# A change to a kernel

A Trainium2 kernel in raw Bass. Each change is traced through the code before it is run; then its result is given, and at the end why.

## The inputs

From the reference program:

~~~python
D_MODEL = 1024
BATCH = 1
SEQ = 256
DEPTH = 2
CHUNK = 64
N_A_LAYERS = DEPTH // 2
N_B_LAYERS = DEPTH - N_A_LAYERS
MIX_WIDTH = D_MODEL
MEM_TOKENS = 256
MEM_HEADS = 4
MEM_WIDTH = D_MODEL // 4
MEM_HEAD_DIM = MEM_WIDTH // MEM_HEADS
A_WIDTH = MIX_WIDTH - MEM_WIDTH
A_HEADS = 4
A_HEAD_DIM = A_WIDTH // A_HEADS
A_CONV = 4
B_HEAD_DIM = 64
B_HEADS = A_WIDTH // B_HEAD_DIM
B_WIDTH = B_HEADS * B_HEAD_DIM
BAND_CHUNKS = 9
BAND = BAND_CHUNKS * CHUNK
KV_PAD = BAND - CHUNK
MAX_REL = 128
REL_SIZE = MAX_REL + CHUNK
D_FF = ((8 * D_MODEL // 3 + 127) // 128) * 128
FFN_CONV = 3
A_IN = 4 * A_WIDTH + 2 * A_HEADS + MEM_WIDTH
B_IN = B_WIDTH + MEM_WIDTH
EPS = 1e-6
D_FF_2 = 2816
N_NORMS = 6
HEAD_DIM = 64
CONV_CH = 512
CONV_K = 31
SWA_HQ = 8
SWA_HKV = 2
SWA_G = SWA_HQ // SWA_HKV
WINDOW = 128
BLK = 128
FOX_H = 16
AB_IN = 2 * CONV_CH + SWA_HQ * HEAD_DIM + 2 * SWA_HKV * HEAD_DIM
AB_OUT = CONV_CH + SWA_HQ * HEAD_DIM
FOX_IN = 3 * FOX_H * HEAD_DIM + FOX_H
NEG = -1e30
def setup_inputs(seed=0):
    out = dict(first_inputs(seed))
    for name, value in second_inputs(seed + 1).items():
        if name != "x":
            out[name + "_2"] = value
    return out
def setup_inputs(seed=0):
    import zlib
    import numpy as np
    out = dict(_drawn_inputs(seed))
    spreads = {}
    factors = {'a_conv_b': 5.126, 'ffn_conv_b': 3.146, 'conv_ln_b_2': 3.628}
    for name, (base, spread) in spreads.items():
        noise = np.random.default_rng([zlib.crc32(name.encode()), seed]).standard_normal(out[name].shape)
        drawn = base * np.exp(spread * noise) if base else spread * noise
        out[name] = __import__('jax').numpy.asarray(drawn.astype(out[name].dtype))
    for name, factor in factors.items():
        out[name] = (out[name] * factor).astype(out[name].dtype)
    return out
~~~

## The kernel

This version passes the check below. Parts that the changes do not touch are left out, as marked.

~~~python
from contextlib import ExitStack
import concourse.bass as bass
from concourse import mybir
F32 = mybir.dt.float32
F32R = mybir.dt.float32r
BF16 = mybir.dt.bfloat16
ALU = mybir.AluOpType
ACT = mybir.ActivationFunctionType
AXX = mybir.AxisListType.X
P = 128
D = 1024
NCH = D // P
SEQ = 256
NTB = SEQ // P
HALF = 512
RING = 10
# ... lines 17 to 22 left out
FCH = DFF // P
A_WIDTH = 768
A_HEADS = 4
A_DH = A_WIDTH // A_HEADS
ACH = A_WIDTH // P
VA = A_DH + 1
DH = 64
# ... lines 30 to 34 left out
CONV_K = 31
# ... lines 36 to 38 left out
XW = 4 * (QUADS - 1) + SEQ
# ... lines 40 to 43 left out
CAUSAL = 3 * P
# ... lines 45 to 76 left out
ORDER = ["M0", "M1", "GQ", "VO0", "VO1", "VO2"] + [("ffn", 0)] + \
        ["VA", "VB"] + [("ffn", 1)] + [("ffn", 2)] + ["ABQ", "ABK", "GU0", "GU1"] + [("ffn", 3)] + [("ffn", 4)] + \
        ["FV0", "FVB", "FVA"] + [("ffn", 5)]
GI = {name: n for n, name in enumerate(ORDER)}
TI = {name: n for n, name in enumerate(g for g in ORDER if g not in
                                       ("VO0", "VO1", "VO2", "VA", "VB", "GU0", "GU1", "FVB", "FVA", "FV0"))}
OUT = {"a": (34, [6, 7, 0, 1, 2, 3, 4, 5], 2), "band": (128, [6, 7, 0, 1, 2, 3, 4, 5], 4),
       "swa": (282, [4, 5, 6, 7, 0, 1, 2, 3], 4), "fox": (446, [0, 1, 2, 3, 4, 5, 6, 7], 4)}
EVENTS = ["a", 0, "band", 1, 2, "swa", 3, 4, "fox", 5]
EV = {name: n for n, name in enumerate(EVENTS)}
POST = 4
FINAL = EV[1]
FREED = {}
# ... lines 90 to 123 left out
C_MIX, C_FFN, C_KV, C_FINAL, C_ACW, C_ACB, C_AHG = 0, 16, 32, 40, 48, 96, 108
C_NG2, C_LNG, C_LNB = 128, 224, 228
C_FCW = [256, 384]
C_FCB = [256 + 66, 384 + 66]
C_CW, C_CB = 512, 636
NORMS = {"a": (1, 1, 0, C_MIX), 0: (2, 2, 1, C_FFN), "kv": (3, 3, 2, C_KV), "band": (3, 4, 2, C_MIX + 8), "kv2": (3, 5, 2, C_KV),
# ... lines 130 to 155 left out
def build(nc, x, mem, norm_mix_g, norm_ffn_g, a_w_in, a_gate_b, a_conv_w, a_conv_b, a_head_g, a_w_out,
# ... lines 157 to 161 left out
    with ctx:
        def sb(name, shape, dt=F32):
            return ctx.enter_context(nc.sbuf_tensor(name, shape, dt))
        def sem(name):
            return ctx.enter_context(nc.semaphore(name))
        w_hi = sb("w_hi", [P, RING, SLOTE], F32R)
        with nc.sbuf_tensor("raw", [P, RING, SLOTE], F32) as raw:
# ... lines 169 to 172 left out
        with nc.sbuf_tensor("tk", [P, NTB, HALF], F32) as tk:
            pass
        hid_even = sb("hid_even", [P, 2, 2, SEQ], F32R)
        with nc.sbuf_tensor("stack_b", [P, 2 * HALF], F32) as stack_b:
# ... lines 177 to 179 left out
        with nc.sbuf_tensor("post_g", [P, D], F32) as post_g:
# ... lines 181 to 190 left out
        ident = sb("ident", [P, P])
# ... lines 192 to 210 left out
        emm = sb("emm", [P, NTB, A_HEADS])
        small = sb("small", [P, 2, 12])
        tap_w = sb("tap_w", [P, CCH, 4, QUADS])
        fold = sb("fold", [P, GRP])
# ... lines 215 to 220 stand in the diff
        with nc.sbuf_tensor("rowf", [P, CAUSAL], F32R) as rowf:
            pass
        misc = sb("misc", [P, 4 * CAUSAL])
        with nc.sbuf_tensor("aux", [P, B_HEADS * CAUSAL], F32) as aux:
# ... lines 225 to 232 left out
        e_sb = [aux[:, 3072:3072 + CAUSAL], aux[:, 3072 + CAUSAL:3840],
                tk[:, 0, 0:CAUSAL], tk[:, 1, 0:CAUSAL]]
# ... lines 235 to 276 left out
        conv_gate = [cv[:, 2 + b, :] for b in range(NTB)]
# ... lines 278 to 281 left out
        def act_part(part, c, b):
            return act_parts[:, part, c, b * P:(b + 1) * P]
# ... lines 284 to 303 left out
        def slot_size(t):
            return 4 * NARROW if t in NARROW_SLOTS else 2 * HALF
        two = [ctx.enter_context(nc.psum_tensor(f"two{j}", [P, 1024], F32)) for j in range(4)]
        bank = [two[j // 2][:, j % 2 * 512:(j % 2 + 1) * 512] for j in range(8)]
# ... lines 308 to 314 left out
        pj, tb, st = bank[4:6], bank[6:8], bank[3]
        num_at = [bank[6], bank[2], bank[6], bank[7]]
        def hm_turned(b, c):
            return (tb if c >= 3 else pj)[b][:, c % 3 * P:(c % 3 + 1) * P]
        place, before = {}, {}
        for phase, ways in WAYS.items():
            for n, way in enumerate(ways):
                earlier = [k for k in range(n) if ways[k] == way]
                place[PAIR0[phase] + n] = two[way]
                before[PAIR0[phase] + n] = PAIR0[phase] + earlier[-1] + 1 if earlier else 0
        landed = [sem(f"landed{r}") for r in range(RING)]
        hi_done = sem("hi_done")
        lo_done = sem("lo_done")
        w_tm = sem("w_tm")
        w_dn = sem("w_dn")
        pj_full = [sem(f"pj_full{b}") for b in range(NTB)]
        pj_free = [sem(f"pj_free{b}") for b in range(NTB)]
        t_full = [sem(f"t_full{b}") for b in range(NTB)]
# ... lines 333 to 335 left out
        ah = sem("ah")
        al = sem("al")
# ... lines 338 to 434 left out
        cv_var = sem("cv_var")
        cv_std = sem("cv_std")
        cv_z = sem("cv_z")
        cv_silu = sem("cv_silu")
# ... lines 439 to 444 stand in the diff
        stored = sem("stored")
        block = ctx.enter_context(nc.Block())
        def cols(c0, c=0, n=1):
            return par[:, c0 + c:c0 + c + n]
        @block.sync
        def _(sp):
            def slot_free(t):
                if t < RING:
                    return
                kind, n = FREED[t - RING]
                sp.wait_ge({"tm": w_tm, "pj": pj_full[1], "gu": gu_full, "fp": fp_full, "dn": w_dn, "acc": acc_full}[kind], n)
# ... lines 456 to 469 left out
            def ffn(f, w_gate, g0, w_up, u0, w_down, between=None):
                gv, uv = by_rows(w_gate), by_rows(w_up)
                for i in range(4):
                    t = FFN_AT[f] + i
                    slot_free(t)
                    dst = raw[:, t % RING, 0:2 * HALF].rearrange("p (k n) -> p k n", k=2)
                    sp.dma_start(dst[:, :, 0:FW], gv[:, 2 * i:2 * i + 2, g0:g0 + FW]).then_inc(landed[t % RING], 16)
                    sp.dma_start(dst[:, :, FW:2 * FW], uv[:, 2 * i:2 * i + 2, u0:u0 + FW]).then_inc(landed[t % RING], 16)
# ... lines 478 to 493 left out
            for half in range(2):
                sp.dma_start(mem_tok[:, 0, half * HALF:(half + 1) * HALF],
                             mem[0, 0:P, half * HALF:(half + 1) * HALF]).then_inc(mem_in[half], 16)
# ... lines 497 to 525 left out
            def load_relb(h):
                sp.wait_ge(acc_full, 4 * EV["a"] + 4)
# ... lines 528 to 546 left out
            for j in range(2):
                for i in range(4):
                    t = GROUPS[f"GU{j}"][0] + i
                    slot_free(t)
                    dst = raw[:, t % RING, 0:2 * HALF].rearrange("p (k n) -> p k n", k=2)
# ... lines 552 to 571 left out
            for b in range(NTB):
                for half in range(2):
                    sp.wait_ge(x_upd, 4 * EV[5] + 2 * b + half + 1)
                    sp.dma_start(out[0, b * P:(b + 1) * P, half * HALF:(half + 1) * HALF],
                                 x_tok[:, b, half * HALF:(half + 1) * HALF]).then_inc(stored, 16)
            sp.wait_ge(stored, 16 * 4)
        @block.gpsimd
        def _(pool):
            nc.gpsimd.memset(eps[:, 0:1], EPS)
            nc.gpsimd.memset(eps[:, 1:2], 4 * EPS)
            nc.gpsimd.memset(ident[:, :], 0.0).then_inc(ident_ready, 1)
# ... lines 583 to 638 left out
            pool.wait_ge(acc_full, 4 * EV["band"] + 4)
# ... lines 640 to 680 left out
            pool.wait_ge(w_dn, FREED[OUT["swa"][0] + 1][1])
# ... lines 682 to 686 left out
        def _(act):
            split = [0]
            def splits(upto):
                while split[0] <= min(upto, SLOTS - 1):
                    t = split[0]
                    act.wait_ge(landed[t % RING], LANDED[t])
                    n = slot_size(t)
                    nc.scalar.copy(w_hi[:, t % RING, 0:n], raw[:, t % RING, 0:n]).then_inc(hi_done, 1)
                    split[0] += 1
            def fetch_table(function):
                nc.scalar.activation(fetch[:, :], eps[:, 0:1], function)
            def moment_x(ni, b):
# ... lines 699 to 706 left out
                nc.scalar.activation(ssx[:, b:b + 1], ssx[:, b:b + 1], ACT.Sqrt, bias=eps[:, 0:1], scale=1.0 / D).then_inc(std_x, 1)
            def moment_h0(e, b):
                p, scale = e - POST, (1.0 if EVENTS[e] in OUT else 4.0) / D
                bias = eps[:, 0:1] if EVENTS[e] in OUT else eps[:, 1:2]
                act.wait_ge(acc_full, 4 * e + 2 * b + 1)
                gain = 1.0 if EVENTS[e] in OUT else rx[:, b:b + 1]
                nc.scalar.activation(junk[:, 0:HALF], acc[b][0], ACT.Square, scale=gain, accum_out=ssh[:, b, 0:1]).then_inc(sq_h, 1)
                act.wait_ge(sq_h, 4 * p + 2 * b + 1)
                nc.scalar.activation(msh[:, b:b + 1], ssh[:, b, 0:1], ACT.Identity, bias=bias, scale=scale).then_inc(sum_h, 1)
            def moment_h1(e, b):
                p, scale = e - POST, (1.0 if EVENTS[e] in OUT else 4.0) / D
                gain = 1.0 if EVENTS[e] in OUT else rx[:, b:b + 1]
                act.wait_ge(acc_full, 4 * e + 2 * b + 2)
                nc.scalar.activation(junk[:, HALF:D], acc[b][1], ACT.Square, scale=gain, accum_out=ssh[:, b, 1:2]).then_inc(sq_h, 1)
                act.wait_ge(sq_h, 4 * p + 2 * b + 2)
                act.wait_ge(sum_h, 2 * p + b + 1)
                nc.scalar.activation(msh[:, b:b + 1], ssh[:, b, 1:2], ACT.Sqrt, bias=msh[:, b:b + 1], scale=scale).then_inc(std_h, 1)
            def normed_hi(key, b, between=None):
                idx, inst, ni, col = NORMS[key]
                alone = b == 0 and ahead(idx)
                for c in range(NCH):
# ... lines 728 to 733 left out
                    nc.scalar.activation(act_part(0, c, b), x_turned(idx, b, c), ACT.Copy, scale=cols(col, c)).then_inc(ah, 1)
            def arrive(e, key, table, tail=True):
                first = OUT[EVENTS[e]][0] + NCH if EVENTS[e] in OUT else FFN_AT[EVENTS[e]] + 6 * STEPS
                ni = NORMS[key][2]
                fetch_table(ACT.Sqrt)
                def second_block():
                    if e >= POST:
                        moment_h1(e, 1)
                    if e == FINAL:
                        moment_x(N_FINAL, 1)
                if e >= POST:
                    moment_h0(e, 0)
                    moment_h1(e, 0)
                    moment_h0(e, 1)
                if e == FINAL:
                    moment_x(N_FINAL, 0)
                normed_hi(key, 0, second_block)
                splits(first + 3)
                moment_x(ni, 0)
                normed_hi(key, 1)
                if not tail:
                    return
                moment_x(ni, 1)
                splits(first + 5)
                if table:
                    fetch_table(table)
            def rx_ready(key, b):
                act.wait_ge(rx_done, 2 * NORMS[key][2] + b + 1)
            def whole(name, b):
                act.wait_ge(pj_full[b], GI[name] + 1)
            def ffn(f, conv):
                first = FFN_AT[f]
                def silu(b):
                    whole(("ffn", f), b)
                    rx_ready(f, b)
                    nc.scalar.activation(gate_t[b], pj[b][:, 0:FW], ACT.Silu, scale=rx[:, b:b + 1]).then_inc(ff_ga[b], 1)
# ... lines 770 to 772 left out
                def take(b):
# ... lines 774 to 776 left out
                    nc.scalar.copy(gu_t[b][:, FW:2 * FW], pj[b][:, FW:2 * FW]).then_inc(pj_free[b], 1)
# ... lines 778 to 799 left out
                for s in range(1, STEPS):
# ... lines 801 to 806 left out
                    if conv:
                        if n > 1:
                            act.wait_ge(ff_act, n - 1)
                        for k in range(2):
                            c = 2 * s + k
                            ins = nc.scalar.activation(gate_cv_all[:, k, :], gate_all[:, k, :], ACT.Identity,
                                                       bias=cols(C_FCB[f], c), scale=cols(C_FCW[f] + 2 * FCH, c))
# ... lines 814 to 825 left out
                    if s == LAST:
                        act.wait_ge(w_dn, FREED[down_slots(f, LAST - 2) + 1][1])
# ... lines 828 to 835 left out
            def turned(name, dst, b, n):
                act.wait_ge(t_full[b], TI[name] + 1)
                nc.scalar.copy(dst, tb[b][:, 0:n * P].rearrange("p (k t) -> p k t", k=n)).then_inc(t_free[b], 1)
            def exps(phase, n):
                kind, h, _ = PAIRS[phase][n]
                g = PAIR0[phase] + n
                sm = small[:, g % 2, :]
                act.wait_ge(h_max, g + 1)
                if g >= 2:
                    act.wait_ge(h_pt, g - 1)
                for half in range(2):
                    src = place[g][:, half * 512:] if kind.startswith("mem") else \
                        (s_band if kind == "band" else s_sb)[:, g % 2, half * CAUSAL:]
                    for b, (lo, hi) in enumerate(cuts(kind)):
                        c = 2 * half + b
                        ins = nc.scalar.activation(p_sb[:, g % 2, half * 512 + lo:half * 512 + hi], src[:, lo:hi], ACT.Exp,
                                                   bias=sm[:, c:c + 1], scale=DH ** -0.5, accum_out=sm[:, 4 + c:5 + c])
                if kind == "swa":
                    ins = nc.scalar.activation(sm[:, 8:12], sm[:, 8:12], ACT.Exp)
                ins.then_inc(h_exp, 1)
            def pt_copy(phase, n):
                kind, _, _ = PAIRS[phase][n]
                g, w = PAIR0[phase] + n, width(kind)
                act.wait_ge(h_pt, g + 1)
                if g >= 2:
                    act.wait_ge(h_o, g - 1)
                nc.scalar.copy(pt_sb[:, g % 2, :].rearrange("p (a n) -> p a n", a=2)[:, :, 0:w],
                               place[g][:, :].rearrange("p (a n) -> p a n", a=2)[:, :, 0:w]).then_inc(h_ptc, 1)
            def o_hi(phase, n):
                g, (kind, _, c) = PAIR0[phase] + n, PAIRS[phase][n]
                act.wait_ge(h_o, g + 1)
                nc.scalar.copy(out_whole(kind, c, 0), place[g][:, 0:SEQ]).then_inc(h_ohi, 1)
# ... lines 868 to 878 left out
            def log_sigmoid(n, k):
                act.wait_ge(gates_z, n)
                nc.scalar.activation(lf_sb[:, :, 0:k], za_sb[:, :, 0:k], ACT.Exp, scale=-1.0).then_inc(gates_e, 1)
                act.wait_ge(gates_e, 2 * n - 1)
                nc.scalar.activation(za_sb[:, :, 0:k], lf_sb[:, :, 0:k], ACT.Ln, bias=1.0).then_inc(gates_e, 1)
            act.wait_ge(ident_ready, 1)
            fetch_table(ACT.Sqrt)
            def mem_hi(b, half):
                act.wait_ge(xt_full, 2 * b + half + 1)
                nc.scalar.copy(act_parts[:, 0, 4 * half:4 * half + 4, b * P:(b + 1) * P],
                               acc[b][half].rearrange("p (k t) -> p k t", k=4)).then_inc(ah, 4)
# ... lines 890 to 911 left out
            def take_vo(j, b):
                name = f"VO{j}"
                whole(name, b)
                if j == 0:
                    nc.scalar.activation(vaug[:, b, 0:2, 0:A_DH], pj[b][:, 0:2 * A_DH].rearrange("p (h e) -> p h e", h=2), ACT.Copy,
                                         scale=rx[:, b:b + 1])
# ... lines 918 to 924 left out
                ins.then_inc(pj_free[b], 1)
            def last_tap(name):
                act.wait_ge(fp_taken, PI[name] + 1)
                for m in range(2):
                    c = a_chunk(name) + m
                    ins = nc.scalar.activation(qk[:, c, :], raw_qk[:, m, :], ACT.Identity, bias=cols(C_ACB, c),
                                               scale=cols(C_ACW + 3 * 12, c))
# ... lines 932 to 936 left out
            def exp_decay(h):
                act.wait_ge(ml_x, h + 1)
                nc.scalar.activation(e_sb[h], p_sb[:, h % 2, 0:CAUSAL], ACT.Exp).then_inc(ml_e, 1)
# ... lines 940 to 956 left out
            nc.scalar.activation(emm[:, :, :], emm[:, :, :], ACT.Exp, scale=-1.0).then_inc(gates_em, 1)
# ... lines 958 to 986 left out
            for b in range(NTB):
                act.wait_ge(pj_free[b], GI["VO1"] + 1)
            nc.scalar.activation(o_gate[:, :, 0:SEQ], o_gate[:, :, 0:SEQ], ACT.Sigmoid).then_inc(gate_open, 1)
# ... lines 990 to 993 left out
            def head_squares(stage):
# ... lines 995 to 1003 left out
                nc.scalar.activation(small[:, 1, 4 * stage:4 * stage + 4], small[:, 0, 4 * stage:4 * stage + 4], ACT.Sqrt,
                                     bias=eps[:, 0:1], scale=1.0 / A_DH).then_inc(ml_std, 1)
            def heads_hi(stage):
                for b in range(NTB):
                    act.wait_ge(ml_t, 2 * stage + b + 1)
                    for c in range(3 * stage, 3 * stage + 3):
                        nc.scalar.activation(act_part(0, c, b), hm_turned(b, c), ACT.Copy, scale=cols(C_AHG, c)).then_inc(ml_yhi, 1)
# ... lines 1011 to 1016 left out
            arrive(EV["a"], 0, ACT.Silu)
            ffn(0, True)
            arrive(EV[0], "kv", None, tail=False)
            def take_v(name, b, at, n):
                whole(name, b)
                rx_ready("kv", b)
                to_values(b, at, 0, n).then_inc(pj_free[b], 1)
            def hi_chunk(key, c, b):
                nc.scalar.activation(act_part(0, c, b), acc[b][c // 4][:, c % 4 * P:(c % 4 + 1) * P], ACT.Copy,
                                     scale=cols(NORMS[key][3], c)).then_inc(ah, 1)
            def band_hi(b):
                if b == 0:
                    whole("VA", 0)
                for c in range(NCH):
                    if b and c % 4 == 0:
                        act.wait_ge(al, 16 * NORMS["kv"][1] + 8 * b + c + 4)
                    if b and c % 2 == 0:
                        act.wait_ge(w_tm, FREED[108 + c // 2][1]) if c < 6 else whole("VA", 1)
                    hi_chunk("band", c, b)
            def keys_hi(half):
                act.wait_ge(fp_full, PI["Q2"] + 1) if half else act.wait_ge(w_tm, FREED[PART_AT["Q2"]][1])
                for b in range(NTB):
                    for c in range(4 * half, 4 * half + 4):
                        hi_chunk("kv2", c, b)
            band_hi(0)
            splits(113)
            band_hi(1)
            moment_x(NORMS["kv"][2], 1)
            take_v("VA", 0, 0, HALF)
            splits(114)
            take_v("VA", 1, 0, HALF)
            splits(119)
            exps("band", 0)
            splits(122)
            pt_copy("band", 0)
            splits(123)
            o_hi("band", 0)
# ... lines 1054 to 1057 left out
            exps("band", 1)
            splits(128)
            pt_copy("band", 1)
            splits(130)
            o_hi("band", 1)
            exps("band", 2)
            splits(131)
            exps("band", 3)
            splits(132)
            pt_copy("band", 2)
            exps("band", 4)
# ... lines 1069 to 1076 left out
            take_v("VB", 1, HALF, SEQ)
            o_hi("band", 4)
            exps("band", 5)
            splits(136)
            exps("band", 6)
            pt_copy("band", 5)
            splits(137)
            o_hi("band", 5)
            pt_copy("band", 6)
            exps("band", 7)
            splits(139)
            o_hi("band", 6)
            pt_copy("band", 7)
            splits(140)
            o_hi("band", 7)
            splits(141)
            arrive(EV["band"], 1, ACT.Silu)
# ... lines 1094 to 1105 stand in the diff
            def take_turned_u(c):
                act.wait_ge(u_full, c)
                nc.scalar.copy(cv[:, c, :], bank[2][:, 0:SEQ]).then_inc(u_taken[c], 1)
            def take_key(b):
                to_tkq("ABK", "swa", b, P)
                to_values(b, 0, P, P).then_inc(pj_free[b], 1)
            def conv_out(c):
                act.wait_ge(cv_pe, c + 1)
                nc.scalar.activation(cv[:, c, :], bank[4 + c][:, 0:SEQ], ACT.Identity, bias=cols(C_CB, c)).then_inc(cv_pe_out, 1)
            to_tkq("ABQ", "swa", 0).then_inc(pj_free[0], 1)
            splits(275)
            to_tkq("ABQ", "swa", 1).then_inc(pj_free[1], 1)
            splits(277)
            take_key(0)
            splits(278)
            take_key(1)
            splits(279)
# ... lines 1123 to 1148 stand in the diff
            o_hi("swa", 2)
            pt_copy("swa", 3)
            splits(289)
            o_hi("swa", 3)
            fetch_table(ACT.Sqrt)
# ... lines 1154 to 1160 left out
            nc.scalar.activation(rstd_c, bank[5][:, 0:SEQ], ACT.Sqrt, bias=eps[:, 0:1]).then_inc(cv_std, 1)
            for c in range(CCH):
                act.wait_ge(cv_z, c + 1)
                nc.scalar.activation(sqv[:, c, :], cv[:, c, :], ACT.Silu, bias=cols(C_LNB, c),
                                     scale=cols(C_LNG, c)).then_inc(cv_silu, 1)
# ... lines 1166 to 1168 left out
            arrive(EV["swa"], 3, ACT.Silu)
            ffn(3, False)
            arrive(EV[3], 4, ACT.Silu)
            ffn(4, False)
            arrive(EV[4], "fox", ACT.Exp)
            def take_values(name, at, b, n):
# ... lines 1175 to 1183 stand in the diff
            take_values("FVA", SEQ * 2, 0, NARROW)
            splits(432)
            take_values("FVA", SEQ * 2, 1, NARROW)
            splits(435)
# ... lines 1188 to 1204 stand in the diff
            for b in range(NTB):
                moment_h0(EV[5], b)
                moment_h1(EV[5], b)
        @block.vector
        def _(dve):
# ... lines 1210 to 1215 left out
            def splits(upto):
                while split[0] <= min(upto, SLOTS - 1):
                    t = split[0]
                    dve.wait_ge(hi_done, t + 1)
                    r, n = t % RING, slot_size(t)
                    nc.vector.tensor_tensor(w_lo[:, r, 0:n], raw[:, r, 0:n], w_hi[:, r, 0:n], ALU.subtract).then_inc(lo_done, 1)
                    split[0] += 1
            def root_x(ni, b):
                dve.wait_ge(std_x, 2 * ni + b + 1)
                nc.vector.reciprocal(rx[:, b:b + 1], ssx[:, b:b + 1]).then_inc(rx_done, 1)
            def rx_ready(key, b):
                dve.wait_ge(rx_done, 2 * NORMS[key][2] + b + 1)
            def normed_lo(key, b, halves=(0, 1)):
                idx, inst, ni, col = NORMS[key]
                for half in halves:
                    dve.wait_ge(ah, 16 * inst + 8 * b + 4 * half + 4)
# ... lines 1232 to 1272 left out
            def arrive(e, key, tail=True):
                first = OUT[EVENTS[e]][0] + NCH if EVENTS[e] in OUT else FFN_AT[EVENTS[e]] + 6 * STEPS
                ni = NORMS[key][2]
                residual(e, 0)
                if e == FINAL:
                    final_norm(0)
                if e < POST:
                    residual(e, 1)
                else:
                    gained(e, 1, 0)
                normed_lo(key, 0, [0])
                if e == FINAL:
                    final_norm(1)
                if e >= POST:
                    gained(e, 1, 1)
                    added(e, 1)
                normed_lo(key, 0, [1])
                splits(first + 3)
                root_x(ni, 0)
                normed_lo(key, 1)
                if not tail:
                    return
                root_x(ni, 1)
                splits(first + 5)
            def ffn(f, conv):
                first = FFN_AT[f]
                def gated(b):
                    dve.wait_ge(ff_ga[b], f + 1)
                    nc.vector.tensor_tensor(hid_t[b], pj[b][:, FW:2 * FW], gate_t[b], ALU.mult).then_inc(pj_free[b], 1)
# ... lines 1302 to 1322 left out
                def halves_sum(part, f, s, dst):
                    dve.wait_ge(ff_half[part], wide(f, s))
                    nc.vector.tensor_tensor(dst, wide_half(part, 0), half_sb[part], ALU.add).then_inc(ff_sum[part], 1)
# ... lines 1326 to 1379 left out
            def scores(phase, n):
# ... lines 1381 to 1388 left out
                else:
# ... lines 1390 to 1394 left out
                    for half in range(2):
                        bias = swab[:, n % 2, half * CAUSAL:(half + 1) * CAUSAL] if kind == "swa" else causal[:, :]
# ... lines 1397 to 1412 left out
            def probs(phase, n):
                kind, _, _ = PAIRS[phase][n]
                g = PAIR0[phase] + n
                sm = small[:, g % 2, :]
                dve.wait_ge(h_exp, g + 1)
                if kind == "swa":
                    step(nc.vector.tensor_tensor(sm[:, 4:8], sm[:, 4:8], sm[:, 8:12], ALU.add))
                step(nc.vector.reciprocal(sm[:, 4:8], sm[:, 4:8]))
                for half in range(2):
                    for b, (lo, hi) in enumerate(cuts(kind)):
                        p = p_sb[:, g % 2, half * 512 + lo:half * 512 + hi]
                        ins = nc.vector.tensor_scalar(p, p, sm[:, 4 + 2 * half + b:5 + 2 * half + b], None, ALU.mult)
                ins.then_inc(h_p, 1)
# ... lines 1426 to 1440 left out
            def gate_logits(name, key, b, lo, n, bias):
                dve.wait_ge(pj_full[b], GI[name] + 1)
# ... lines 1443 to 1445 left out
            def sigmoid_start(name, k, zcol):
                for b in range(NTB):
                    dve.wait_ge(pj_free[b], GI[name] + 1)
# ... lines 1449 to 1455 left out
            def take_mem(j, b):
                dve.wait_ge(pj_full[b], GI[f"M{j}"] + 1)
                nc.vector.tensor_copy(tk[:, b, 0:SEQ], pj[b][:, 0:SEQ])
                nc.vector.tensor_copy(mv[:, j, b, :], pj[b][:, SEQ:HALF]).then_inc(pj_free[b], 1)
            def mem_lo(b, half):
                dve.wait_ge(ah, 8 * b + 4 * half + 4)
# ... lines 1462 to 1494 left out
            def take_gq(b):
                gate_logits("GQ", "a", b, 0, GATES, gate_b[:, :])
                nc.vector.tensor_scalar(tk[:, b, 0:SEQ], pj[b][:, GATES:NARROW], rx[:, b:b + 1], None, ALU.mult).then_inc(pj_free[b], 1)
# ... lines 1498 to 1568 left out
            def heads_lo(stage):
                for b in range(NTB):
                    dve.wait_ge(ml_yhi, 6 * stage + 3 * b + 3)
                    for c in range(3 * stage, 3 * stage + 3):
                        nc.vector.scalar_tensor_tensor(out=act_part(1, c, b), in0=hm_turned(b, c), scalar=cols(C_AHG, c),
                                                       in1=act_part(0, c, b), op0=ALU.mult, op1=ALU.subtract).then_inc(ml_ylo, 1)
# ... lines 1575 to 1644 left out
            for b in range(NTB):
                dve.wait_ge(pj_free[b], GI["VO2"] + 1)
# ... lines 1647 to 1652 left out
            arrive(EV["a"], 0)
            ffn(0, True)
            arrive(EV[0], "kv", tail=False)
            def lo_chunk(key, c, b):
                nc.vector.scalar_tensor_tensor(out=act_part(1, c, b), in0=acc[b][c // 4][:, c % 4 * P:(c % 4 + 1) * P],
                                               scalar=cols(NORMS[key][3], c), in1=act_part(0, c, b), op0=ALU.mult,
# ... lines 1659 to 1666 stand in the diff
                    dve.wait_ge(ah, 16 * NORMS["kv2"][1] + 8 * half + 4 * b + 4)
                    for c in range(4 * half, 4 * half + 4):
                        lo_chunk("kv2", c, b)
            def take_part(name, src, dst):
                dve.wait_ge(fp_full, PI[name] + 1)
                nc.vector.tensor_tensor(dst, src.rearrange("p (k t) -> p k t", k=2), rstd2, ALU.mult).then_inc(fp_taken, 1)
# ... lines 1673 to 1677 left out
            root_x(NORMS["kv"][2], 1)
            splits(115)
            dve.wait_ge(rstd_ps, SPREAD.index("kv") + 1)
# ... lines 1681 to 1718 left out
            probs("band", 5)
            scores("band", 6)
            splits(136)
            probs("band", 6)
# ... lines 1723 to 1725 left out
            probs("band", 7)
# ... lines 1727 to 1729 left out
            splits(141)
            arrive(EV["band"], 1)
            ffn(1, True)
            arrive(EV[1], 2)
            ffn(2, False)
# ... lines 1735 to 1743 stand in the diff
            def take_turned_u(c):
                dve.wait_ge(u_full, c)
                nc.vector.tensor_copy(cv[:, c, :], bank[3][:, 0:SEQ]).then_inc(u_taken[c], 1)
            splits(275)
            turned("ABQ", qk[:, 0:4, :], 0, 0, 4).then_inc(t_free[0], 1)
            splits(277)
            turned("ABQ", qk[:, 0:4, :], 1, 0, 4).then_inc(t_free[1], 1)
            splits(278)
            for b in range(NTB):
# ... lines 1753 to 1785 stand in the diff
            for c in range(CCH):
                nc.vector.tensor_tensor(cv[:, c, :], cv[:, c, :], bank[4][:, 0:SEQ], ALU.subtract).then_inc(cv_c, 1)
            dve.wait_ge(cv_std, 1)
            step(nc.vector.reciprocal(rstd_c, rstd_c))
# ... lines 1790 to 1795 left out
            arrive(EV["swa"], 3)
            ffn(3, False)
            arrive(EV[3], 4)
            ffn(4, False)
            arrive(EV[4], "fox")
            def take_fvb(b):
                gate_logits("FVB", "fox", b, NARROW - FOX_H, FOX_H, fox_b[:, :])
                nc.vector.tensor_scalar(vtok[:, b, D - NARROW + FOX_H:D], pj[b][:, 0:NARROW - FOX_H], rx[:, b:b + 1], None,
                                        ALU.mult).then_inc(pj_free[b], 1)
# ... lines 1805 to 1842 left out
            for m in range(4):
# ... lines 1844 to 1849 left out
                    o_lo("fox", 2 * m - 1)
                if m < 3:
                    take_pair(m + 1, 0)
                probs("fox", 2 * m)
# ... lines 1854 to 1865 stand in the diff
                residual(EV[5], b)
        @block.tensor
        def _(pe):
            def mm(dst, a, w, start, stop):
                return nc.tensor.matmul(dst, a, w, start=start, stop=stop, skip_group_check=True)
# ... lines 1871 to 1875 left out
            def project(name, b, between=None):
                a, ns, n = GROUPS[name]
                per = NCH // ns
                if GI[name]:
                    pe.wait_ge(pj_free[b], GI[name])
                for k in range(NCH):
                    t = a + k // per
# ... lines 1883 to 1885 left out
                    if k % per == 0:
                        slot_ready(t)
                    hi, lo = whole_slot(t, per)
                    mm(pj[b][:, 0:n], act_part(0, k, b), hi[:, k % per, :], k == 0, False)
                    mm(pj[b][:, 0:n], act_part(0, k, b), lo[:, k % per, :], False, False)
                    ins = mm(pj[b][:, 0:n], act_part(1, k, b), hi[:, k % per, :], False, k == NCH - 1)
                    if b and k % per == per - 1 and k < NCH - 1:
                        ins.then_inc(w_tm, 1)
                ins.then_inc(pj_full[b], 1)
            def first_project(name, b, key, mid=None):
                a, ns, n = GROUPS[name]
                per, inst = NCH // ns, NORMS[key][1]
                if GI[name]:
                    pe.wait_ge(pj_free[b], GI[name])
                for k in range(NCH):
                    if k % per == 0:
                        slot_ready(a + k // per)
                    hi, lo = whole_slot(a + k // per, per)
                    pe.wait_ge(ah, 16 * inst + 8 * b + k + 1)
                    mm(pj[b][:, 0:n], act_part(0, k, b), hi[:, k % per, :], k == 0, False)
                    mm(pj[b][:, 0:n], act_part(0, k, b), lo[:, k % per, :], False, False)
                if mid:
                    mid()
                for k in range(NCH):
                    hi, lo = whole_slot(a + k // per, per)
                    pe.wait_ge(al, 16 * inst + 8 * b + k + 1)
                    ins = mm(pj[b][:, 0:n], act_part(1, k, b), hi[:, k % per, :], False, k == NCH - 1)
                    if b and k % per == per - 1 and k < NCH - 1:
                        ins.then_inc(w_tm, 1)
                ins.then_inc(pj_full[b], 1)
            def turn(name, b, n, src=None):
                pe.wait_ge(pj_free[b], GI[name] + 1)
                if TI[name]:
                    pe.wait_ge(t_free[b], TI[name])
                src = tk[:, b, :] if src is None else src
                for c in range(n):
                    ins = nc.tensor.transpose(tb[b][:, c * P:(c + 1) * P], src[:, c * P:(c + 1) * P], ident[:, :])
                ins.then_inc(t_full[b], 1)
            def turn_x(key, b):
                idx = NORMS[key][0]
                for half in range(2):
                    if idx == 1:
                        pe.wait_ge(x_in[b], 16)
                    elif idx - 2 == FINAL:
# ... lines 1930 to 1932 left out
                    for c in range(4 * half, 4 * half + 4):
                        ins = nc.tensor.transpose(x_turned(idx, b, c), x_tok[:, b, c * P:(c + 1) * P], ident[:, :])
                        if c == 0 and b == 0 and ahead(idx):
                            ins.then_inc(xt_full, 1)
                    ins.then_inc(xt_full, 1)
# ... lines 1938 to 1945 stand in the diff
                slot_ready(t)
                hi, lo = whole_slot(t, 4)
                for k in range(4):
                    c = 4 * i + k
                    if normed:
                        pe.wait_ge(ah, normed(c))
                        pe.wait_ge(al, normed(c))
                    for j in range(2):
                        d, w = dst[:, j * SEQ:(j + 1) * SEQ], slice(j * P, (j + 1) * P)
                        mm(d, hi[:, k, w], act_parts[:, 0, c, :], c == 0 and j == 0, False)
                        mm(d, hi[:, k, w], act_parts[:, 1, c, :], False, False)
                        ins = mm(d, lo[:, k, w], act_parts[:, 0, c, :], False, c == NCH - 1)
                ins.then_inc(fp_full if i else w_tm, 1)
            def ffn(f, conv):
                def turn_hid(b):
                    turn(("ffn", f), b, 4 if conv else 2, gu_t[b] if conv else hid_t[b])
                def gate_or_up(s, part):
# ... lines 1963 to 1971 left out
                    else:
                        pe.wait_ge(pj_free[part], GI[("ffn", f)] + 1)
                    for i in range(2):
                        t = gate_slots(f, s) + 2 * part + i
                        slot_ready(t)
                        hi, lo = whole_slot(t, 4)
# ... lines 1978 to 1989 left out
                        ins.then_inc(gu_full if i else w_tm, 1)
                def down(s, b, halves=(0, 1)):
# ... lines 1992 to 1997 left out
                    for half in halves:
                        for k in range(2):
                            t = down_slots(f, s) + k
                            slot_ready(t)
                            hi, lo = whole_slot(t, 2)
# ... lines 2003 to 2033 left out
            def out_chunk(phase, ready, i, b, halves=(0, 1), last=1):
# ... lines 2035 to 2038 left out
                hi, lo = whole_slot(t, 2)
# ... lines 2040 to 2070 left out
            def scores(phase, n):
# ... lines 2072 to 2075 left out
                dst = [place[g][:, half * 512:(half + 1) * 512] for half in range(2)]
# ... lines 2077 to 2127 left out
            def all_taken(name, last_turn):
                for b in range(NTB):
                    pe.wait_ge(pj_free[b], GI[name] + 1)
# ... lines 2131 to 2138 left out
            def first_slot(b, i):
                a, ns, n = GROUPS["M0"]
                per = NCH // ns
                hi, lo = whole_slot(a + i, per)
# ... lines 2143 to 2152 left out
                if i == ns - 1:
                    ins.then_inc(pj_full[b], 1)
                elif b:
                    ins.then_inc(w_tm, 1)
# ... lines 2157 to 2209 left out
            def numerator(h):
# ... lines 2211 to 2217 left out
                dst = num_at[h]
                nc.tensor.matmul(dst[:, 0:VA], pt_sb[:, h % 2, 0:P], vaug[:, 0, h, :], start=True, stop=True, skip_group_check=True)
                nc.tensor.matmul(dst[:, VA:2 * VA], pt_sb[:, h % 2, P:2 * P], vaug[:, 0, h, :], start=True, stop=False, skip_group_check=True)
                nc.tensor.matmul(dst[:, VA:2 * VA], pt_sb[:, h % 2, 2 * P:3 * P], vaug[:, 1, h, :], start=False, stop=True,
                                 skip_group_check=True).then_inc(ml_num, 1)
            def turn_heads(stage):
                for b in range(NTB):
                    if stage:
                        pe.wait_ge(ml_h, 3 + b)
                    else:
                        pe.wait_ge(pj_free[b], GI["VO2"] + 1)
# ... lines 2229 to 2258 left out
            pe.wait_ge(pj_free[0], GI["VO0"] + 1)
# ... lines 2260 to 2265 left out
            pe.wait_ge(pj_free[1], GI["VO0"] + 1)
# ... lines 2267 to 2314 left out
            def band_normed(c):
                return 16 * NORMS["band"][1] + NCH + c + 1
            def keys_normed(c):
                return 16 * NORMS["kv2"][1] + 8 * (c // 4) + 4 + c % 4 + 1
            def band_part(name, dst, i):
                if i == 0 and name in ("Q2", "K0", "K1", "K2"):
                    pe.wait_ge(fp_taken, PI[name] - 1)
                part(name, dst, i, {"QM": band_normed, "K0": keys_normed}.get(name))
            def band_ready(c, b):
                pe.wait_ge(h_olo, PAIR0["band"] + (c - 6 if c >= 6 else c + 2) + 1)
            def band_out(i, b):
                if i == 0:
                    pe.wait_ge(h_olo, PAIR0["band"] + (6 if b else 3))
                out_chunk("band", band_ready, i, b)
            turn_x("kv", 0)
            first_project("VA", 0, "kv", lambda: turn_x("kv", 1))
            first_project("VA", 1, "kv")
            band_part("QM", bank[7], 0)
            band_part("QM", bank[7], 1)
            spread_rstd("kv", bank[6])
            pe.wait_ge(pj_free[0], GI["VA"] + 1)
            band_part("Q0", bank[4], 0)
            pe.wait_ge(fp_taken, PI["QM"] + 1)
            scores("band", 0)
            band_part("Q0", bank[4], 1)
            pe.wait_ge(pj_free[1], GI["VA"] + 1)
# ... lines 2341 to 2372 left out
            for b in range(NTB):
                pe.wait_ge(pj_free[b], GI["VB"] + 1)
# ... lines 2375 to 2399 left out
            def stack(i):
                for b in range(NTB):
                    pe.wait_ge(pj_free[b], GI["GU0"] + 1)
                for g in range(2):
# ... lines 2404 to 2407 left out
                    for b in range(NTB):
                        for r in range(4):
                            lo, hi = (0, CONV_K + P - r) if b == 0 else (CONV_K + P - r, XW)
# ... lines 2411 to 2415 left out
            def turn_u(c):
                for b in range(NTB):
                    pe.wait_ge(pj_free[b], GI[f"GU{c // 2}"] + 1)
# ... lines 2419 to 2423 left out
            def conv(c, q0=0, q1=QUADS):
# ... lines 2425 to 2430 left out
                if c < 2:
                    pe.wait_ge(pj_free[c], GI["GU1"] + 1)
                else:
                    pe.wait_ge(h_olo, PAIR0["swa"] + 3)
                for q in range(q0, q1):
                    for g in range(4):
                        ins = nc.tensor.matmul(bank[4 + c][GRP * g:GRP * g + GRP, 0:SEQ], tap_cols(c, g)[:, GRP * q:GRP * q + GRP],
                                               stacked(c, g)[:, 4 * q:4 * q + SEQ], start=q == 0, stop=q == QUADS - 1,
                                               skip_group_check=True)
# ... lines 2440 to 2515 left out
            def fox_part(m, which, i):
# ... lines 2517 to 2519 left out
                if i == 0 and m == 0:
                    pe.wait_ge(pj_free[which], GI["FVA"] + 1)
# ... lines 2522 to 2599 left out
~~~

## The check

Each version is built for the chip and then run in the instruction-level simulator with its race detector on. The run must end, and the outputs must be finite and agree with the reference within bounds. A version can fail by a data race, a semaphore race, a deadlock, NaN or inf, wrong values, a read of memory that it has not written, or a refusal by the build. The simulator fills memory that was never written with NaN and refuses most reads of bytes that still belong to an earlier tile.

## Change 1, to the kernel above

~~~diff
--- before.py
+++ after.py
@@ -215,6 +215,7 @@
         shift = sb("shift", [P, CONV_K + P])
         ssx = sb("ssx", [P, NTB])
         rx = sb("rx", [P, NTB])
+        half_rx = sb("half_rx", [P, NTB])
         ssh = sb("ssh", [P, NTB, 2])
         msh = sb("msh", [P, NTB])
         rs = sb("rs", [P, NTB])
@@ -439,6 +440,8 @@
         cv_hi = sem("cv_hi")
         cv_lo = sem("cv_lo")
         swab_ready = sem("swab_ready")
+        rx_halved = sem("rx_halved")
+        cv_tanh = sem("cv_tanh")
         cv_gate = [sem(f"cv_gate{b}") for b in range(NTB)]
         cv_pe = sem("cv_pe")
         cv_pe_out = sem("cv_pe_out")
@@ -1094,12 +1097,19 @@
             ffn(1, True)
             arrive(EV[1], 2, ACT.Silu)
             ffn(2, False)
-            arrive(EV[2], "swa", ACT.Sigmoid)
+            arrive(EV[2], "swa", ACT.Exp)
+            for b in range(NTB):
+                rx_ready("swa", b)
+            nc.scalar.mul(half_rx[:, :], rx[:, :], 0.5).then_inc(rx_halved, 1)
+            act.wait_ge(rx_halved, 1)
             def take_gate(j, b):
                 whole(f"GU{j}", b)
-                rx_ready("swa", b)
-                nc.scalar.activation(conv_gate[b], pj[b][:, 0:SEQ], ACT.Sigmoid,
-                                     scale=rx[:, b:b + 1]).then_inc(cv_gate[b], 1)
+                if j:
+                    act.wait_ge(pj_free[b], GI["GU0"] + 1)
+                h = half_rx[:, b:b + 1]
+                nc.scalar.activation(conv_gate[b], pj[b][:, 0:SEQ], ACT.Tanh, scale=h).then_inc(cv_tanh, 1)
+                act.wait_ge(cv_tanh, 2 * j + b + 1)
+                nc.scalar.activation(conv_gate[b], conv_gate[b], ACT.Identity, bias=h, scale=h).then_inc(cv_gate[b], 1)
             def copy_stacked(c, i):
                 act.wait_ge(x_full, 4 * c + 2 * i + 1)
                 nc.scalar.copy(stacked(c, 2 * i), bank[2][:, 0:XW]).then_inc(x_act, 1)
@@ -1123,26 +1133,25 @@
             take_gate(0, 0)
             splits(280)
             exps("swa", 0)
+            exps("swa", 1)
             splits(281)
-            exps("swa", 1)
             take_gate(0, 1)
             pt_copy("swa", 0)
             splits(282)
             pt_copy("swa", 1)
             o_hi("swa", 0)
             copy_stacked(0, 0)
-            splits(284)
+            splits(283)
             take_gate(1, 0)
             o_hi("swa", 1)
+            exps("swa", 2)
             copy_stacked(0, 1)
             splits(285)
-            exps("swa", 2)
+            take_gate(1, 1)
+            exps("swa", 3)
+            take_turned_u(2)
+            pt_copy("swa", 2)
             splits(286)
-            exps("swa", 3)
-            take_gate(1, 1)
-            splits(287)
-            pt_copy("swa", 2)
-            take_turned_u(2)
             conv_out(0)
             splits(288)
             conv_out(1)
@@ -1175,9 +1184,8 @@
                 whole(name, b)
                 rx_ready("fox", b)
                 to_values(b, at, 0, n).then_inc(pj_free[b], 1)
+            take_values("FV0", 0, 0, HALF)
             splits(428)
-            take_values("FV0", 0, 0, HALF)
-            splits(429)
             take_values("FV0", 0, 1, HALF)
             splits(431)
             log_sigmoid(2, FOX_H)
@@ -1188,17 +1196,20 @@
             for m in range(4):
                 t = fox_slots(m, 0)
                 splits(t + 8)
+                if m == 3:
+                    o_hi("fox", 5)
                 exps("fox", 2 * m)
-                if m:
+                if m in (1, 2):
                     o_hi("fox", 2 * m - 1)
                 splits(t + 9)
                 exps("fox", 2 * m + 1)
                 pt_copy("fox", 2 * m)
-                splits(t + 10)
+                splits(t + (11 if m == 3 else 10))
                 pt_copy("fox", 2 * m + 1)
                 o_hi("fox", 2 * m)
+            splits(455)
             o_hi("fox", 7)
-            splits(459)
+            splits(457)
             arrive(EV["fox"], 5, ACT.Silu)
             ffn(5, False)
             fetch_table(ACT.Sqrt)
@@ -1659,8 +1670,10 @@
                                                op1=ALU.subtract).then_inc(al, 1)
             def band_lo(b, halves=(0, 1)):
                 for c in [4 * half + i for half in halves for i in range(4)]:
-                    if c % 4 == 0:
-                        dve.wait_ge(ah, 16 * NORMS["band"][1] + 8 * b + c + 4)
+                    if b:
+                        dve.wait_ge(ah, 16 * NORMS["band"][1] + 8 + c + 1)
+                    elif c % 4 == 0:
+                        dve.wait_ge(ah, 16 * NORMS["band"][1] + c + 4)
                     lo_chunk("band", c, b)
             def keys_lo(half):
                 for b in range(NTB):
@@ -1735,9 +1748,8 @@
             arrive(EV[2], "swa")
             def take_u(j, b):
                 dve.wait_ge(cv_gate[b], j + 1)
-                nc.vector.scalar_tensor_tensor(out=tk[:, b, j * SEQ:(j + 1) * SEQ], in0=pj[b][:, SEQ:HALF], scalar=rx[:, b:b + 1],
-                                               in1=conv_gate[b], op0=ALU.mult,
-                                               op1=ALU.mult).then_inc(pj_free[b], 1)
+                nc.vector.tensor_tensor(tk[:, b, j * SEQ:(j + 1) * SEQ], pj[b][:, SEQ:HALF], conv_gate[b],
+                                        ALU.mult).then_inc(pj_free[b], 1)
             def copy_stacked(c, i):
                 dve.wait_ge(x_full, 4 * c + 2 * i + 2)
                 nc.vector.tensor_copy(stacked(c, 2 * i + 1), bank[3][:, 0:XW]).then_inc(x_dve, 1)
@@ -1753,33 +1765,30 @@
                 turned("ABK", qk[:, 4:5, :], b, 0, 1).then_inc(t_free[b], 1)
             splits(279)
             take_u(0, 0)
-            splits(280)
             scores("swa", 0)
             scores("swa", 1)
+            probs("swa", 0)
+            splits(280)
+            probs("swa", 1)
             splits(281)
-            probs("swa", 0)
             take_u(0, 1)
-            probs("swa", 1)
             splits(282)
             take_turned_u(1)
             o_lo("swa", 0)
             copy_stacked(0, 0)
-            splits(284)
-            take_u(1, 0)
             scores("swa", 2)
             o_lo("swa", 1)
+            take_u(1, 0)
             copy_stacked(0, 1)
-            splits(285)
+            splits(284)
             scores("swa", 3)
             probs("swa", 2)
-            splits(286)
+            splits(285)
             take_u(1, 1)
+            take_turned_u(3)
             probs("swa", 3)
-            splits(287)
-            take_turned_u(3)
             splits(288)
             o_lo("swa", 2)
-            splits(289)
             o_lo("swa", 3)
             splits(291)
             dve.wait_ge(cv_mu, 1)
@@ -1854,12 +1863,13 @@
                 scores("fox", 2 * m + 1)
                 splits(t + 9)
                 probs("fox", 2 * m + 1)
-                splits(t + 10)
+                splits(t + (11 if m == 3 else 10))
                 if m < 3:
                     take_pair(m + 1, 1)
             o_lo("fox", 6)
+            splits(454)
             o_lo("fox", 7)
-            splits(459)
+            splits(457)
             arrive(EV["fox"], 5)
             ffn(5, False)
             for b in range(NTB):
@@ -1938,8 +1948,7 @@
             def spread_rstd(key, dst):
                 for b in range(NTB):
                     pe.wait_ge(rx_done, 2 * NORMS[key][2] + b + 1)
-                    ins = nc.tensor.matmul(dst[:, b * P:(b + 1) * P], rx[:, b:b + 1].to_broadcast([P, P]), ident[:, :],
-                                           start=True, stop=True, skip_group_check=True)
+                    ins = nc.tensor.transpose(dst[:, b * P:(b + 1) * P], rx[:, b:b + 1].to_broadcast([P, P]), ident[:, :])
                 ins.then_inc(rstd_ps, 1)
             def part(name, dst, i, normed=None):
                 t = PART_AT[name] + i
~~~

### Trace

**1. Hunks in order.**
- New `half_rx` [P,2] in SBUF; new semaphores `rx_halved`, `cv_tanh`.
- ACT gate: `Sigmoid` becomes `Tanh` plus an affine `Identity`; the table prefetch becomes Exp.
- ACT swa order: exps, splits, gates, `take_turned_u(2)` move.
- ACT fox: FV0 takes move; `o_hi("fox", 5)` precedes `exps("fox", 6)`; split bounds change.
- DVE `band_lo(1)`: `ah` waits per chunk. DVE `take_u`: `tensor_tensor` without `rx`.
- DVE swa order: scores, probs, `take_u`, splits move. DVE fox: bounds 453, 454, 457.
- PE `spread_rstd`: matmul becomes `transpose`, into `dst`.

**2. half_rx and the gate.** `rx_ready("swa", b)` runs for both b before `nc.scalar.mul(half_rx, rx, 0.5)`, and `act.wait_ge(rx_halved, 1)` follows, so a same-engine stale scalar is excluded. Could the wait on `rx_done` for b=1 block? DVE's `arrive` runs `root_x(ni, 1)` before its `splits(first + 5)`; it needs `moment_x(ni, 1)`, already issued by ACT. It does not block.
Values: t = tanh(rx·p/2), then h·t + h with h = rx/2 gives rx·sigmoid(rx·p). `take_u` multiplies by raw `pj[b][:, SEQ:HALF]`, so the product equals the old one. The Trainium skill's ScalarE page lists tanh in exp's set, with cheap functions in every set. The bias and scale are [128,1] SBUF operands, which are legal.

**3. Counts and overwrites of the gate.** The calls run (0,0), (0,1), (1,0), (1,1), so `cv_tanh` reaches 1, 2, 3, 4 and each wait `2*j+b+1` matches. `conv_gate[0]` is `cv[:, 2, :]`. The j=1 tanh waits on `pj_free[b] >= GI["GU0"]+1`, signalled by `take_u(0, b)`, its last reader. `take_turned_u(2)` overwrites it after `u_full`; `turn_u` waits on both `pj_free` values of GU1, which `take_u(1, b)` raises. The lines that raise `u_full` are left out; its wait values are unchanged.

**4. Slot map.** swa out occupies 282..289, and FFN 2 ends at 267 (268 is `first` of its arrive). With ABQ at 268, GU1 ends at 281, so GU0 is 274..277 and GU1 278..281. The attention chunks 4..7 come first in `OUT["swa"]`, so slots 282..285 go with pairs 0..3. Slot 284 is not wanted until pair 2's `o_lo`. Lowering ACT's 284 to 283 before `take_gate(1, 0)`, and DVE's 284 to after `copy_stacked(0, 1)`, therefore starves neither GU1 nor pairs 0 and 1.
DVE reaches `splits(288)` before `o_lo("swa", 2)`. ACT reaches 288 before `o_hi("swa", 2)`. Slot 288 needs 278, which GU1 b=1 frees earlier.

**5. Early swa pairs.** Can `exps("swa", 1)` before `splits(281)` stall? It needs DVE `scores("swa", 1)`; the old DVE also ran that before 281. `probs` 0 and 1 need only `h_exp`. DVE's 280 is now after `scores` 0 and 1; slot 280 belongs to GU1. Whether PE touches 280 before those scores is in left-out lines; no printed line says it does.

**6. Later swa pairs.** DVE now runs `scores("swa", 2)` before `take_u(1, 0)`. Could PE want `pj_free[0] >= GI["GU1"]+1` first? `conv(0)` wants it, but `conv(0)` uses all four `stacked(0, g)`. The last DVE copy, `copy_stacked(0, 1)`, came after `scores("swa", 2)` in the old order. PE's scores 2 therefore precede `conv(0)`, and that cycle closes.
`exps("swa", 3)` now follows `take_gate(1, 1)`. The old DVE ran `take_u(1, 1)` before `probs("swa", 3)`, so GU1 b=1 cannot depend on pair 3's probabilities.
`take_turned_u(2)` before `pt_copy("swa", 2)`, and `take_turned_u(3)` before `probs("swa", 3)`, need PE to turn u before it waits on `h_ptc` for pair 2 or `h_p` for pair 3. That PE sequence is left out. This remains a deadlock risk, not a finding.

**7. FV0 and fox.** `arrive(EV[4], "fox")` ends with 427 split on both engines. FV0 is four slots, 422..425, so taking b=0 before 428 and b=1 before 429 holds.
For m=3, t = 442 (446 − 4): ACT splits 450, 451, 453, and slot 453 needs 443 freed. Pair 3's parts were taken during m=2, so it is free. Slots 454 and 455 need 444 and 445, also pair 3's. Bound 457 replaces 459, and `arrive` itself continues to `first+5` = 459.
Can `o_hi("fox", 5)` before `exps("fox", 6)` wait on something from `exps` 6? DVE runs `o_lo("fox", 2*m - 1)` before `probs("fox", 2*m)`, and that `o_lo` pairs with `o_hi` 5. PE's output 5 thus already had to finish before probabilities 6 existed. It closes.
DVE 453 precedes `o_lo` 6; ACT 453 precedes `pt_copy` 7. DVE 454 needs ACT's 455 run, issued before `o_hi` 7. No cycle.

**8. band_lo(1), data.** For c=0 DVE waits for `ah` base+8+1 (base 16·inst), which ACT's `hi_chunk("band", 0, 1)` raises. `lo_chunk` reads `act_part(0, 0, 1)`, exactly that chunk; c=3 waits base+12, c=7 base+16. The overwritten `act_part(1, c, 1)` was read by PE in VA b=1. ACT waited on `w_tm` for slot 108+c//2 at even c below 6, or on the whole of VA for c=6. `first_project` raises `w_tm` after its lo matmul, so the read is over. Bytes are ordered.

**9. band_lo(1), bank.** `acc[1][0]` holds chunks 0..3, 512 fp32, one bank. After the first `ah`, DVE reads chunk 0 while ACT may read chunk 1 of that bank. Formerly `c + 4` kept DVE off until ACT left the bank. The Trainium skill's PSUM page says that two engines on one bank and quadrant collide, reads against reads included. On hardware this is a genuine hazard. Both accesses are reads and touch disjoint columns, so no data dependence is unordered; only a checker that counts read-read sharing of a bank would stop here. ACT's waits for GU, Silu and heads keep engines on separate turns elsewhere, so the rest of the printed code does not settle the point.

**10. spread_rstd.** The old result is rx_broadcast.T @ ident; the transpose computes the same, dst[i, j] = rx[j]. Input and output are both fp32, the identity is 128×128, and the PE writes PSUM. The broadcast operand was already a TensorE operand. Each call overwrites its own 128 columns, and an fp32 transpose is legal on trn2. The value and the `rstd_ps` increment stay.

**11. Weighing.** No certain fault on bytes, values or counts emerges. The riskiest new access is DVE's chunk-wise read of `acc[1][c // 4]`; its bytes are closed by `dve.wait_ge(ah, 16 * NORMS["band"][1] + 8 + c + 1)`, leaving a read-read bank overlap as the main way to fail. Next comes a hang at `take_turned_u(2)` or `take_turned_u(3)` against the hidden PE order. The forecast is a pass, with the bank overlap as the chief reserve.

Verdict before the run: it passes the check (chance of passing: 63 in 100).

### Result

The version failed with a data race.

~~~text
PsumBankConflict: PSUM bank conflict (core 0): DVE READ(two1) and the earlier Activation READ(two1) both use PSUM bank 2, partitions 0-31, and nothing orders them: the earlier instruction is Activation instruction #339 and engine DVE is only synchronized with Activation instructions through #338.
Prior Instruction I-1907 : ACT Activation out=[dt.float32r@act_parts_set+384:[[4096, 128], [1, 128]]] in=[dt.float32@two1_set+128:[[1024, 128], [1, 128]], 0, dt.float32@par_set+9:[[640, 128], [1, 1]], 0] func=ActivationFunctionType.Copy  update:S[ah]++1
Current Instruction I-4877 : DVE TensorScalarPtr wait:S[ah]>=73 out=[dt.float32r@act_parts_set+2176:[[4096, 128], [1, 128]]] in=[dt.float32@two1_set:[[1024, 128], [1, 128]], dt.float32@par_set+8:[[640, 128], [1, 1]], dt.float32r@act_parts_set+128:[[4096, 128], [1, 128]]] op0=AluOpType.mult reverse0=False op1=AluOpType.subtract reverse1=False apply_transpose=False is_tensor_scalar_addr=False is_scalar_tensor_tensor=True is_tensor_tensor_scan=False negate_second_output=False  update:S[al]++1
~~~

## Trying a fix

Step 9 found it: instance 4 gives `ah` 16·4 + 8 + 1 = 73, the message's wait. DVE reads chunk 0 of `two1`, bank 2, unordered against ACT's #339, chunk 1 at offset 128. A repair must count all four chunks of the half; other printed lo waits do.

~~~diff
--- before.py
+++ after.py
@@ -1671,8 +1671,6 @@
             def band_lo(b, halves=(0, 1)):
                 for c in [4 * half + i for half in halves for i in range(4)]:
-                    if b:
-                        dve.wait_ge(ah, 16 * NORMS["band"][1] + 8 + c + 1)
-                    elif c % 4 == 0:
-                        dve.wait_ge(ah, 16 * NORMS["band"][1] + c + 4)
+                    if c % 4 == 0:
+                        dve.wait_ge(ah, 16 * NORMS["band"][1] + 8 * b + c + 4)
                     lo_chunk("band", c, b)
             def keys_lo(half):
~~~

For b=1 the waits become 76 at c=0 and 80 at c=4, so ACT has finished the four reads of a bank before DVE enters it. No count or buffer changes, and these waits held in the passing kernel. The Tanh gate, `spread_rstd` and the new orders stay. The remaining risk is a later fault that this stop hid, chiefly `take_turned_u(2)` or `take_turned_u(3)` against PE's left-out order. Chance of passing: 82 in 100.

The patched version passed the check.

The run bears out the cause: the patch cures the fault by restoring the original waits for all four chunks of a bank, with no order beyond those. It gives up only the per-chunk overlap in `band_lo(1)`. The patched version, not run on a chip, passed with the other hunks together; none was proven alone. The try's "other printed lo waits do" is false for `heads_lo`: `3 * b + 3` counts three chunks, all that it reads there. Its "must" is too strict as well: if ACT waited, after each of its reads, for DVE's read of that chunk, the two would also be kept apart.

## Why change 1 failed

By the Trainium skill's PSUM page, two engines on one bank and quadrant conflict, two reads included, when they access it at the same time, whichever columns they touch. Before the change, `8 * b + c + 4` at each fourth chunk let DVE in only after ACT's four reads of that bank; the change's `8 + c + 1` lets it in after the first. A chip would be harmed where the reads overlap in time: the page measured ScalarE reading with VectorE reading as `PSUM_COLLISION`, with wrong data.

The trace in hindsight. Step 9 found the place and called it a genuine hazard on hardware. It gave the page's rule and noted that `c + 4` formerly kept DVE off the bank. It then wrote that "only a checker that counts read-read sharing of a bank would stop here", which is true. The forecast of a pass in step 11 then supposed, without ground, that this check is not such a checker.

Its "disjoint columns" settle the data dependence but are no comfort about the bank, since the page reports the collision for disjoint columns too. Its remark that waits elsewhere keep engines on separate turns has no bearing on this pair. The printed `band_hi` and `band_lo` do settle the point: no wait in them orders ACT's read of chunk 1 against DVE's read of chunk 0. Step 8 is right about bytes but proves nothing about the bank, and step 11, which ranked the overlap first among the risks, should have taken it as the deciding fault.

The hang feared in step 6 for `take_turned_u(2)` and `take_turned_u(3)` did not occur: the patched version keeps both in their new places, and its run ended and passed.

To carry over. When a wait for a group of chunks is split into per-chunk waits, check whether the group wait also kept two engines off one PSUM bank: two engines that access one bank and quadrant at the same time conflict, even where both only read and the columns differ.
